# A change to a kernel

A Trainium2 kernel in raw Bass. Each change is traced through the code before it is run; then its result is given, and at the end why.

## The inputs

From the reference program:

~~~python
D_MODEL = 1024
BATCH = 1
SEQ = 512
DEPTH = 1
D_MIX = D_MODEL
HEAD_DIM = 64
ATTN_WIDTH = D_MIX // 2
CONV_WIDTH = D_MIX - ATTN_WIDTH
N_HEADS = ATTN_WIDTH // HEAD_DIM
N_KV_HEADS = 2
GQA_GROUP = N_HEADS // N_KV_HEADS
KV_WIDTH = N_KV_HEADS * HEAD_DIM
N_CONV_GROUPS = CONV_WIDTH // HEAD_DIM
WINDOW = 128
CONV_K = 3
IN_WIDTH = ATTN_WIDTH + 2 * KV_WIDTH + 3 * CONV_WIDTH
N_KEYS = 128
N_EXPERTS = N_KEYS * N_KEYS
PEER_HEADS = 8
PEER_TOPK = 16
D_KEY = 256
D_HALF = D_KEY // 2
PEER_CHUNK = 128
EPS = 1e-6
NEG = -1e30
DEPTH_2 = 2
N_MIXERS = 2
MLA_HEADS = 8
MLA_Q_LORA = 256
MLA_KV_LORA = 256
MLA_NOPE = 128
MLA_ROPE = 64
MLA_V = 128
ROPE_THETA = 10000.0
Q_BLOCK = 128
HGRN_HEADS = 8
HGRN_DK = D_MODEL // HGRN_HEADS
HGRN_DV = D_MODEL // HGRN_HEADS
HGRN_CHUNK = 64
D_FF = ((8 * D_MODEL // 3 + 255) // 256) * 256
D_PLE = 256
LN_EPS = 1e-5
RMS_EPS = 1e-6
DEEPNORM_ALPHA = (2 * DEPTH_2) ** 0.25
DEEPNORM_BETA = (8 * DEPTH_2) ** -0.25
_drawn_inputs = setup_inputs
def setup_inputs(seed=0):
    out = dict(first_inputs(seed))
    for name, value in second_inputs(seed + 1).items():
        if name != "x":
            out[name + "_2"] = value
    return out
def setup_inputs(seed=0):
    import zlib
    import numpy as np
    out = dict(_drawn_inputs(seed))
    spreads = {}
    factors = {'norm1_g': 3.454,
     'b_in': 3.007,
     'attn_sinks': 8.0,
     'attn_out_g': 5.021,
     'conv_out_g': 5.349,
     'b_out': 4.044,
     'norm2_g': 4.016,
     'final_g': 3.237,
     'mla_q_norm_2': 8.0,
     'mla_kv_norm_2': 8.0,
     'hgrn_lb_logits_2': 8.0,
     'hgrn_out_norm_2': 5.839}
    for name, (base, spread) in spreads.items():
        noise = np.random.default_rng([zlib.crc32(name.encode()), seed]).standard_normal(out[name].shape)
        drawn = base * np.exp(spread * noise) if base else spread * noise
        out[name] = __import__('jax').numpy.asarray(drawn.astype(out[name].dtype))
    for name, factor in factors.items():
        out[name] = (out[name] * factor).astype(out[name].dtype)
    return out
~~~

## The kernel

This version passes the check below. Parts that the changes do not touch are left out, as marked.

~~~python
import numpy as np
import concourse.bass as bass
from concourse import mybir
from contextlib import ExitStack
F32 = mybir.dt.float32
F32R = mybir.dt.float32r
U32 = mybir.dt.uint32
I32 = mybir.dt.int32
ALU = mybir.AluOpType
ACT = mybir.ActivationFunctionType
AX = mybir.AxisListType.X
PLANES = 74
P = 128
T = 512
D = 1024
KC = D // P
TB = T // P
RING = 4
SPLIT = 2
BLOCKS = 8
HEADS = 8
HD = 64
NKEY = 128
TOPK = 16
EARLY = 18
TURNING = 2
AMONG = 32
EXP_AT = 14
DENSE = (1, 2, 3)
ROUTES = (1, 2, 0, 3)
ROUTE_STEPS = 143
ROUTES_BEFORE = (1, 2, 4)
DN = P * len(DENSE)
PIECES = 8
TAIL = NKEY - EARLY - len(DENSE) * (TURNING + AMONG)
UP_SLOTS = len(DENSE) * AMONG + TAIL
def route_cost(i):
    return 0.27 if i <= 80 else (1.0 if i < 89 else 0.42) if i < 129 else 2.45 if 132 <= i < 138 else 0.3
def deal_routes():
    dealt = [[] for _ in range(len(DENSE) * AMONG)]
# ... lines 41 to 47 stand in the diff
    return dealt
ROUTE_AT = deal_routes()
def last_slot(tb):
    return max(s for s, steps in enumerate(ROUTE_AT) if (tb, ROUTE_STEPS - 1) in steps)
EXP_SLOTS = {tb: min(s for s, steps in enumerate(ROUTE_AT) if (tb, 129) in steps) for tb in ROUTES[1:]}
ROW_PLANES = (48, 54, 58, 0, 4, 8, 12, 40, 44)
ROWS = len(ROW_PLANES)
def place_rows():
    down = UP_SLOTS
    free = [last_slot(0) + 3, last_slot(0) + 4, last_slot(3) + 3] + [down + 1] * 6
    rows, slot = [], free[0]
    while slot < down - 1:
        b = min(range(3), key=lambda a: free[a])
        slot = max(slot, free[b])
        if slot >= down - 1:
            break
        dot = slot + 2
        if dot >= down - 3:
            dot = max(down + 1, rows[-1][2] + 1)
        add = dot + (1 if dot < down else 2)
        rows.append((slot, b, dot, add))
        free[b] = add + 1
        slot += 1
    left = P - len(rows)
    order = [3, 4, 5, 6, 7, 8, 0, 1, 2]
    for k in range(left):
        dot = max(down + 7 + (NKEY - 10) * k // left, rows[-1][2] + 1)
        b = order[k % ROWS]
        slot = max(free[b], dot - 6)
        rows.append((slot, b, dot, dot + 2))
        free[b] = dot + 3
        assert slot + 2 <= dot and dot < down + NKEY
    return rows
ROWS_AT = place_rows()
USES = [sum(r[1] == ROWS_AT[n][1] for r in ROWS_AT[:n + 1]) for n in range(P)]
USED_BY = [max([m + 1 for m in range(n) if ROWS_AT[m][1] == ROWS_AT[n][1]], default=0) for n in range(P)]
def rows_at(slot, what):
    return [n for n in range(P) if ROWS_AT[n][what] == slot]
GATHER, DOT, ADD = 0, 2, 3
def tile_at(slot):
    phase = min(slot // AMONG, len(DENSE))
    return EARLY + (TURNING + AMONG) * phase + (TURNING if phase < len(DENSE) else 0) + slot - AMONG * phase
FF = 22
ALPHA = (2 * 2) ** 0.25
NEG = -1e30
LOWEST = -3e38
CH = 64
NCH = T // CH
LEVELS = 6
PARTS = [("w_in", 19), ("w_out", 8), ("w_query", 16), ("keys", 2), ("up", NKEY), ("down", NKEY)]
PARTS += [("dqkv", 6), ("uv", 2), ("qk", 6), ("w_o", 8)]
for _i in range(2):
    if _i:
        PARTS += [("hgrn", 32), ("hgrn_o", 8)]
    PARTS += [(f"ffn_in{_i}", 2 * FF), (f"ffn_down{_i}", 24), (f"ple_proj{_i}", 2), (f"ple_gate{_i}", 8)]
FIRST = {}
NTILES = 0
for _name, _n in PARTS:
    FIRST[_name] = NTILES
    NTILES += _n
PRODUCTS = [("w_in", 19), ("w_out", 8), ("w_query", 16), ("keys", 16), ("up", NKEY)]
PRODUCTS += [("dqkv", 6), ("uv", 8), ("qk", 24), ("w_o", 8), ("ffn_in0", 2 * FF), ("ffn_down0", 8),
             ("ple_proj0", 8), ("ple_gate0", 8), ("hgrn", 32), ("hgrn_o", 8), ("ffn_in1", 2 * FF),
             ("ffn_down1", 8), ("ple_proj1", 8), ("ple_gate1", 8)]
PROD = {}
_p = 0
for _name, _n in PRODUCTS:
    PROD[_name] = _p
    _p += _n
NORMS = [("norm1", KC), ("heads", KC), ("norm2", KC), ("final", KC), ("ckv", 2), ("cq", 2), ("mix0", KC), ("ffn0", KC),
         ("mix1", KC), ("ffn1", KC)]
SUMMED = dict(NORMS)
NUMBER = {_name: _i for _i, (_name, _) in enumerate(NORMS)}
NSQ = {}
_s0 = 0
for _name, _n in NORMS:
    NSQ[_name] = _s0
    _s0 += _n
SPLITS = [("norm1", 8), ("mix", 8), ("norm2", 8), ("x_mla", 8), ("ckv", 2), ("cq", 2), ("o_mla", 8), ("mix0", 8),
          ("ff0", FF), ("p0", 2), ("ffn0", 8), ("x_hgrn", 8), ("o_hgrn", 8), ("mix1", 8), ("ff1", FF), ("p1", 2),
# ... lines 128 to 150 left out
def build(nc, stream, ada_w, x_in, params, positions, expert_rows, ple_in, out, gate_map, gelu_map):
    with ExitStack() as ctx:
# ... lines 153 to 430 left out
        def _(pe):
# ... lines 432 to 709 left out
            for phase in range(len(DENSE)):
# ... lines 711 to 719 left out
                with pe.Fori(0, AMONG // 2) as i:
                    for s in range(2):
                        for k in range(KC):
                            up_step(done, i, s, k)
                            if k % 2:
                                at = k // 2
                                if at == 0:
                                    pe.wait_ge(hot2_ready, i * 2 + phase * AMONG + s + 1)
                                    pe.wait_ge(gate_bank_free, i * 2 + phase * AMONG + s + 1)
# ... lines 729 to 731 left out
                done += AMONG
# ... lines 733 to 1027 left out
        def _(act):
# ... lines 1029 to 1186 left out
            def store_gates(phase, half, e):
                act.wait_ge(gate_bank_free, 2 + phase * AMONG + (half + 1) * AMONG // 2)
# ... lines 1189 to 1196 left out
            def hot_rows(phase, b):
# ... lines 1198 to 1200 left out
                act.wait_ge(hot2_begun, phase * AMONG + b + 1)
# ... lines 1202 to 1221 left out
            for phase in range(len(DENSE)):
# ... lines 1223 to 1231 left out
                for b in range(AMONG):
                    slot = phase * AMONG + b
# ... lines 1234 to 1240 left out
                    if b + 2 < AMONG:
                        hot_rows(phase, b + 2)
                    gelu_one(done + b // 2 * 2, b % 2)
                    for i, tb in enumerate(ROUTES):
                        if i and EXP_SLOTS[tb] == slot:
                            exp_gates(i)
                    for n in rows_at(slot, DOT):
# ... lines 1248 to 1257 left out
                done += AMONG
# ... lines 1259 to 1274 left out
            for k in range(TAIL):
                gelu_one(done + k // 2 * 2, k % 2)
                for n in rows_at(len(DENSE) * AMONG + k, DOT):
# ... lines 1278 to 1482 left out
        def _(dve):
# ... lines 1484 to 1790 left out
            def mix(n):
# ... lines 1792 to 1798 left out
                dve.wait_ge(gate_bank_free, 2 + len(DENSE) * AMONG)
# ... lines 1800 to 1856 left out
            for phase in range(len(DENSE)):
                dve.wait_ge(route_taken, phase + 1)
                for b in range(AMONG):
                    slot = phase * AMONG + b
                    for tok in range(4 * b, 4 * b + 4):
                        one_hot(phase, tok)
                    for n in rows_at(slot, ADD):
                        add_value(n)
                    for n in rows_at(slot, DOT):
                        dot(n)
                    for tb, i in ROUTE_AT[slot]:
                        route_step(tb, i)
            for slot in range(len(DENSE) * AMONG, UP_SLOTS):
                for n in rows_at(slot, ADD):
                    add_value(n)
                for n in rows_at(slot, DOT):
# ... lines 1873 to 1892 left out
            for slot in range(UP_SLOTS + NKEY, UP_SLOTS + NKEY + 2):
                for n in rows_at(slot, ADD):
# ... lines 1895 to 2133 left out
        def _(pool):
# ... lines 2135 to 2156 left out
            def split(slot, n, i=0, held=True):
                raw, h, rest = ring[slot], whi[slot % SPLIT], wlo[slot % SPLIT]
                pool.wait_ge(weights_loaded[slot], i * 16 + 16 * (n // RING + 1))
# ... lines 2160 to 2213 left out
            for name in UNSPLIT[1:]:
# ... lines 2215 to 2217 left out
                if name == "dqkv":
                    begun = tile_at(ROWS_AT[0][GATHER]) + 1
                    split_tiles(done, FIRST["up"] + begun)
                    for t in range(begun, NKEY + 2):
                        split((FIRST["up"] + t) % RING, FIRST["up"] + t)
                        for slot in range(UP_SLOTS):
                            if tile_at(slot) + 1 == t:
                                for row in rows_at(slot, GATHER):
# ... lines 2226 to 2417 left out
~~~

## The check

Each version is built for the chip and then run in the instruction-level simulator with its race detector on. The run must end, and the outputs must be finite and agree with the reference within bounds. A version can fail by a data race, a semaphore race, a deadlock, NaN or inf, wrong values, a read of memory that it has not written, or a refusal by the build. The simulator fills memory that was never written with NaN and refuses most reads of bytes that still belong to an earlier tile.

## Change 1, to the kernel above

~~~diff
--- before.py
+++ after.py
@@ -41,7 +41,7 @@
     slot, spent = 0, 0.0
     for tb in ROUTES[1:]:
         for i in range(ROUTE_STEPS):
-            if tb == 0 and i == 132 and slot < AMONG or spent >= (3.4 if slot < AMONG else 2.5):
+            if tb == 0 and i == 132 and slot < AMONG or spent >= (3.4 if slot < AMONG else 2.1):
                 slot, spent = max(slot + 1, AMONG if tb == 0 and i >= 132 else 0), 0.0
             dealt[slot].append((tb, i))
             spent += route_cost(i)
~~~

### Trace

1. The only hunk is in `deal_routes`: the per-slot budget for slots 32 and up falls from 2.5 to 2.1. It alters `ROUTE_AT`, and through it `last_slot(0)`, `last_slot(3)`, `EXP_SLOTS`, `ROWS_AT`, `USES`, `USED_BY` and the DVE, ACT and Pool programs built from them. No shape, buffer size or bank changes.

2. Costs from `route_cost`: i 0..80 cost 0.27, 81..88 cost 1.0, 89..128 cost 0.42, 129..131 cost 0.3, 132..137 cost 2.45, 138..142 cost 0.3. `ROUTES[1:]` is (2, 0, 3), and `dealt` has 96 lists.

3. Slots 0..31 are unchanged at 3.4. Block 2 takes 13 steps a slot in 0..5, has 129 and 130 in slot 12, 132 and 133 in slot 13, and ends with 138..142 in slot 16. Block 0 starts in slot 16 and reaches 120..128 in slot 28 and 129..131 in slot 29. At i = 132 the first clause moves it to slot 32.

4. Block 0 from slot 32. Before, 2.45 < 2.5 let two of the expensive steps share a slot: 132,133 / 134,135 / 136,137 in 32..34, ending in slot 35. Now 2.45 >= 2.1, so 132..137 occupy 32..37 singly, and 138..142 (1.5) fall in slot 38. `last_slot(0)` goes from 35 to 38.

5. Block 3 before: 0..3 in slot 35, ten steps a slot in 36..42, 74..81 in 43, 82..84 in 44, 85..87 in 45, 88..92 in 46, 93..128 in 47..52. Then 129..132 in 53, 133,134 in 54, 135,136 in 55, 137,138 in 56, 139..142 in 57. The last slot is 57, below 64.

6. Block 3 now: 0..2 in slot 38 (1.5 + 0.81 = 2.31), eight steps a slot in 39..47 (3..74), 75..81 in 48, 82..84 in 49, 85..87 in 50, 88..91 in 51. Then 0.42 times five is 2.1 nominally, and rounding decides between five and six steps. With five: 92..126 fill 52..58, 127..132 sit in 59, 133..137 in 60..64, 138..142 in 65. With six: 92..127 fill 52..57, 128..132 sit in 58, 133..137 in 59..63, 138..142 in 64. In both cases the last steps lie in slot 64 or later.

7. Does an index leave `dealt`? The highest slot is 65 of 96, so no list index fails at build.

8. Do the row assertions hold? `TAIL` = 128 - 18 - 102 = 8 and `UP_SLOTS` = 104. `free` starts at 41, 42, 68. Early gathers are 41, 42, 45, 46, ..., 65, 66 (14 rows), then triples 68..70 through 96..98 (24 rows), then 100, 101, 102 with dots 105, 106, 107. That is 41 rows, leaving 87. The first later dot is 111 with slot 105, the last is 111 + 118*86//87 = 227 < 232. Buffer reuse is nine rows, about twelve slots, apart, so `slot + 2 <= dot` holds.

9. Does block 3 finish before it is needed? `DENSE = (1, 2, 3)` makes phase 2 treat block 3, and `ROUTES_BEFORE = (1, 2, 4)` asks for all four routes before phase 2. Phase 2 begins at slot 2 * 32 = 64. The DVE loop issues `dve.wait_ge(route_taken, phase + 1)` first and only then the phase's `route_step(tb, i)` calls.

10. At phase 0 one route is done before the loop, and at phase 1 block 2 has ended in slot 16, so both requirements hold. At phase 2 only three routes are complete. DVE stops at `route_taken >= 3`, while steps 138..142 of block 3 (also 137 in the five-step case) stand behind that wait on its own queue. VectorE is strict FIFO by the Trainium skill's TensorE page, so they cannot pass it.

11. Who raises `route_taken`? The increment and the use of `ROUTES_BEFORE` are in left-out lines. The name, the count 4 and the `TURNING` tiles at each phase start indicate that the third increment follows a turn of block 3's finished routing. That closes a cycle: DVE waits for the taking, the taking waits for the fourth route, and the route waits behind DVE's wait. If the taking did not wait for completion, it would read unfinished routing instead.

12. The remaining places: `EXP_SLOTS[3]` is 58 or 59, inside phase 1, so ACT still issues `exp_gates(3)` before phase 2. The Pool gather loop takes its slots from the same consistent table.

13. Ranking: build arithmetic holds, and the first fault is the stall at slot 64, independent of timing. The forecast is a deadlock, with a race or wrong values only if the unseen handshake is looser than the constants suggest.

Verdict before the run: it deadlocks (chance of passing: 4 in 100).

### Result

The version deadlocked.

~~~text
DeadlockException: Deadlock detected!
simulate(): machine quiescent with 22 timeline(s) still parked — deadlock:
  core 0 I-13297: parked on SemWait { wait: SyncWait { sync_type: semaphore, id: 160, ant_name: Some("route_taken"), wait_mode: sem_ge_imm, wait_value: Some(3), wait_reg: None }, receive_overhead_ns: 11 }
  core 0 I-1616: parked on SemWait { wait: SyncWait { sync_type: semaphore, id: 158, ant_name: Some("route_ready"), wait_mode: sem_ge_imm, wait_value: Some(4), wait_reg: None }, receive_overhead_ns: 29 }
  core 0 I-17151: parked on SemWait { wait: SyncWait { sync_type: semaphore, id: 112, ant_name: Some("tiles_started"), wait_mode: sem_ge_imm, wait_value: Some(132), wait_reg: None }, receive_overhead_ns: 8 }
  core 0 I-19365: parked on SemWait { wait: SyncWait { sync_type: semaphore, id: 107, ant_name: Some("split_ready"), wait_mode: sem_ge_reg, wait_value: None, wait_reg: Some("SP_tmp_18993") }, receive_overhead_ns: 0 }
  core 0 I-7672: parked on SemWait { wait: SyncWait { sync_type: semaphore, id: 159, ant_name: Some("route_turned"), wait_mode: sem_ge_imm, wait_value: Some(3), wait_reg: None }, receive_overhead_ns: 8 }
[cut]
~~~

## Trying a fix

Steps 9 to 11 hold the fault. I-13297 waits for `route_taken` at 3, with block 3's tail queued behind it in slot 64 or later; I-1616 waits for `route_ready` at 4. Step 4 shows where three slots went: block 0's costly steps. Block 3 must end by slot 63, so those steps need their pairing back.

~~~diff
--- before.py
+++ after.py
@@ -42,5 +42,5 @@
     for tb in ROUTES[1:]:
         for i in range(ROUTE_STEPS):
-            if tb == 0 and i == 132 and slot < AMONG or spent >= (3.4 if slot < AMONG else 2.1):
+            if tb == 0 and i == 132 and slot < AMONG or spent >= (3.4 if slot < AMONG else 2.5 if tb == 0 else 2.1):
                 slot, spent = max(slot + 1, AMONG if tb == 0 and i >= 132 else 0), 0.0
             dealt[slot].append((tb, i))
~~~

Block 0 ends in slot 35 again, so block 3, still at 2.1, ends in slot 61 or 62, before the wait at slot 64. The first gather stays at 38. The third row buffer starts at 64 or 65 instead of 60, which moves later gathers; with 65 there are 43 early rows, and the last later dot is 227, below 232. A left-out wait tied to the moved rows or to `EXP_SLOTS[3]` is the remaining risk. Chance of passing: 88 in 100.

The patched version passed the check.

The pass confirms that block 3's routing now ends before the third wait; the patched version was not run on a chip. The patch cures the fault and gives up the lower budget for block 0, whose costly steps share slots 32..34 again. "those steps need their pairing back" is too strong: packing more of block 3's cheap steps into a slot also gains slots. Which rounding case holds, slot 61 or 62, stays open.

## Why change 1 failed

The deciding rule comes from the code and the message: work that a wait needs must be issued before it on an in-order queue. Before the change block 3 ended in slot 57, six slots before the last of phase 1, and only that margin protected the lines. The Trainium skill's TensorE page gives VectorE a strict FIFO, so a chip would hang too (not run).

The trace in hindsight. Steps 9 and 10 decided it, finding block 3's last steps in slot 64 or later, behind the third `route_taken` wait. Recounting gives the same deals at 2.5 and at 2.1, including both rounding cases. The row counts 14, 24, 3 and 87 hold for the 68 case.

Step 11 rested on left-out lines and inferred the handshake from names and `ROUTES_BEFORE`. The parked `route_ready` and `route_turned` waits bear that reading out. The rounding case stays open: either one deadlocks in the failing version, and either one fits before slot 64 in the patched version.

To carry over. When a budget that deals work into slots changes, re-deal it by hand to the last step. Compare that slot with each phase boundary whose wait needs the dealt work finished, because on an in-order queue one slot too late is a deadlock.
